# A change to a kernel

A Trainium2 kernel in raw Bass. Each change is traced through the code before it is run; then its result is given, and at the end why.

## The inputs

From the reference program:

~~~python
D_MODEL = 1024
BATCH = 1
SEQ = 512
DEPTH = 2
N_MEM = 256
N_MIXERS = 2
N_A = (DEPTH + 1) // 2
N_B = DEPTH // 2
MIX_WIDTH = D_MODEL
MEM_HEADS = 4
MEM_HEAD_DIM = MIX_WIDTH // 4 // MEM_HEADS
MEM_WIDTH = MEM_HEADS * MEM_HEAD_DIM
MIXER_WIDTH = MIX_WIDTH - MEM_WIDTH
GLA_HEADS = 4
GLA_DV = MIXER_WIDTH // GLA_HEADS
GLA_DK = GLA_DV // 2
GLA_HK = GLA_HEADS * GLA_DK
GLA_GATE_RANK = 16
GLA_GATE_TAU = 16.0
GLA_CHUNK = 64
GLA_IN = 2 * GLA_HK + MIXER_WIDTH + GLA_GATE_RANK + MEM_WIDTH + MIX_WIDTH
DIL_GROUPS = ((128, 1), (512, 4), (2048, 16))
DIL_HEADS = 6
DIL_HEAD_DIM = MIXER_WIDTH // DIL_HEADS
DIL_IN = len(DIL_GROUPS) * 3 * MIXER_WIDTH + MEM_WIDTH + MIX_WIDTH
ROPE_THETA = 500000.0
ROPE_DIM = DIL_HEAD_DIM // 4
NORM_EPS = 1e-6
CTX_LEN = 256
GRID_W = 64
HG_WIDTH = D_MODEL // 2
HG_DIM = 128
HG_HEADS = HG_WIDTH // HG_DIM
CHUNK = 64
DA_WIDTH = D_MODEL // 4
DA_HEADS = 4
DA_V = DA_WIDTH // DA_HEADS
DA_QK = DA_V // 2
Q_BLOCK = 128
FT_GROUPS = 4
def setup_inputs(seed=0):
    out = dict(first_inputs(seed))
    for name, value in second_inputs(seed + 1).items():
        if name != "x":
            out[name + "_2"] = value
    return out
def setup_inputs(seed=0):
    import zlib
    import numpy as np
    out = dict(_drawn_inputs(seed))
    spreads = {}
    factors = {'mem_norm_w': 8.0,
     'norm_w': 2.813,
     'b_gate': 2.694,
     'gla_norm_w': 5.505,
     'norm_g_2': 3.02,
     'hg_lb_logits_2': 8.0,
     'hg_onorm_2': 8.0,
     'da_subln_2': 8.0}
    for name, (base, spread) in spreads.items():
        noise = np.random.default_rng([zlib.crc32(name.encode()), seed]).standard_normal(out[name].shape)
        drawn = base * np.exp(spread * noise) if base else spread * noise
        out[name] = __import__('jax').numpy.asarray(drawn.astype(out[name].dtype))
    for name, factor in factors.items():
        out[name] = (out[name] * factor).astype(out[name].dtype)
    return out
~~~

## The kernel

This version passes the check below. Parts that the changes do not touch are left out, as marked.

~~~python
# ... lines 1 to 4 stand in the diff
import concourse.bass as bass
from concourse import mybir
F32 = mybir.dt.float32
F32R = mybir.dt.float32r
BF16 = mybir.dt.bfloat16
U16 = mybir.dt.uint16
ALU = mybir.AluOpType
ACT = mybir.ActivationFunctionType
AX = mybir.AxisListType.X
# ... lines 14 to 38 left out
        lo, hi = CW[name]
# ... lines 40 to 90 left out
        self.steps, self.count = [], Counter()
    def add(self, kind, *key):
        self.count[kind] += 1
        self.steps.append((kind, self.count[kind], key))
        return self.count[kind]
class Ring:
    def __init__(self, *aps):
        self.aps, self.until, self.busy, self.i = list(aps), [() for _ in aps], [False] * len(aps), 0
    def full(self):
        return all(self.busy)
    def take(self):
        assert not self.full()
        while self.busy[self.i % len(self.aps)]:
            self.i += 1
        j = self.i % len(self.aps)
        self.i += 1
        self.busy[j] = True
        return j, self.aps[j], self.until[j]
    def done(self, j, *points):
        self.until[j], self.busy[j] = points, False
# ... lines 111 to 113 left out
    def wait_ge(self, name, value):
        if self.met.get(name, 0) < value:
            self.met[name] = value
            self.o.wait_ge(self.sems(name), value)
    def wait_all(self, points):
        for name, value in points:
            self.wait_ge(name, value)
# ... lines 121 to 124 left out
    def activation(self, out, in_, func, **kw):
        need = ACT_SET.get(func)
        if need is not None and need != self.loaded:
            self.o.preload_act_table_set(need)
            self.loaded = need
        return self.o.activation(out, in_, func, **kw)
def interleave(jobs, width):
    live, jobs = [], list(jobs)
    while live or jobs:
        while jobs and len(live) < width:
            live.append(jobs.pop(0))
        for j in list(live):
            if next(j, "end") == "end":
                live.remove(j)
def together(lead, follow, rate, start=0):
    for _ in range(start):
        next(follow, None)
    due = 0
    for _ in lead:
        due += rate
        while due >= 1:
            due -= 1
            next(follow, None)
    for _ in follow:
        pass
class Chunk:
    def __init__(self, slot, view, ready, until, loads):
        self.slot, self.view, self.ready, self.until, self.loads = slot, view, ready, until, loads
class Proj:
    def __init__(self, out, pairs, need, until, copies, free):
        self.out, self.pairs, self.need, self.until, self.copies, self.free = out, pairs, need, until, copies, free
        self.n, self.done = 0, []
# ... lines 157 to 162 left out
        self.K, self.V, self.nt, self.q, self.dirs, self.v, self.outs, self.b = K, V, nt, q, dirs, v, outs, bufs
        self.pair, self.turn, self.prod, self.out, self.need, self.vneed = pair, turn, prod, out, need, vneed
        self.state, self.q_ready, self.steps, self.lv, self.am, self.slots = {}, {}, [], {}, {}, {}
        self.gate = None
        self.cum, self.kt, self.dec = {}, {}, {}
def build(nc, A, out, dump=None):
    with ExitStack() as ctx:
        made = {}
        def sem(name):
            if name not in made:
                made[name] = ctx.enter_context(nc.semaphore("s_" + name))
            return made[name]
        PS = ctx.enter_context(nc.psum_tensor("PS", [128, 8, 512], F32))[:, :, :]
        top = [-(-nc.sbuf_base // 32) * 32]
        def at(name, offset, cols, dt=F32):
# ... lines 178 to 185 left out
        MISC = sb("MISC", 128)
        STAT = sb("STAT", 64 * 8)
        X = sb("X", 4096)
        XC = sb("XC", 2048)
        HT = sb("HT", 8 * 768)
        WR = sb("WR", 2 * 4096)
        HNB = sb("HNB", 1024)
        EX = sb("EX", 4096)
        AR_AT = top[0]
        ARN = (nc.sbuf_usable_end - AR_AT) // 4
        AR = at("AR", AR_AT, ARN)
        XSP = nc.dram_tensor("x_spill", (128, 6144), F32, kind="Internal").ap()
        class Arena:
            def __init__(self, base=AR, size=ARN, at=0):
                self.at, self.base, self.size = at, base, size
            def get(self, cols):
                assert self.at + cols <= self.size, (self.at, cols, self.size)
                self.at += cols
                return self.base[:, self.at - cols:self.at]
# ... lines 205 to 212 left out
        MX = EX[:, 0:2048].rearrange("p (i n) -> p i n", i=2)
        hk = lambda k: HT3[:, k, :]
        xt = lambda i: X3[:, i, :] if i < 4 else XC3[:, i - 4, :]
        NBG, GNW, SUBC, LB = MISC[0:96, 0:4], MISC[:, 4:7], MISC[:, 7:9], MISC[:, 9:11]
# ... lines 217 to 228 left out
        def stat(base, size, n):
            j = 8 * (base + (n - 1) % size)
            return STAT[:, j:j + 8]
        bank = lambda b: PS[:, b, :]
        def banks(*ids):
            return Ring(*[bank(b) for b in ids])
        def pair(b):
            return PS[:, b:b + 2, :]
        P = Plan()
# ... lines 238 to 260 left out
        def proj(out_, pairs, chunk, need, until, copies, free=()):
# ... lines 262 to 278 left out
        def tok(act_k, i, chunk, c0, n, ring, need, dst, eng, scale=None, free=(), K=8):
# ... lines 280 to 284 left out
        def feat(act_k, lo, hi, chunk, c0, m, ring, need, dst, eng, scale=None, free=(), K=8):
# ... lines 286 to 317 left out
        ar = Arena()
# ... lines 319 to 321 left out
        ar = Arena()
# ... lines 323 to 326 left out
        th = norms([Norm(MX[:, i, :], [HT3], 128 * i, vec("mem_norm"), None, [("mem", 16)]) for i in range(2)])
# ... lines 328 to 383 left out
        def project_out(BRv, nb, tiles, gain, extra, wout, copy_to, need=None, after=None, taken=()):
# ... lines 385 to 422 left out
        def modulation(l, halves, mbank, tbank, halves_until=(), m_until=(), t_until=()):
            hring, mb, tb = Ring(*halves), Ring(bank(mbank)), Ring(bank(tbank))
            hring.until, mb.until, tb.until = [halves_until, halves_until], [m_until], [t_until]
            for c in range(12):
                w = load(A["w_mod_2"][l][:, 512 * c:512 * c + 512], 8, 512)
                jh, half, h_until = hring.take()
                j, m, until = mb.take()
                for p in proj(m[0:2, :], [(CV[:, k, :], w.view[:, k, :]) for k in range(8)], w, [], until,
                              [("d", half, m[0:2, :], None)], h_until):
                    yield
                mb.done(j, *p.done)
                yield
                j, t, until = tb.take()
                n = P.add("mod", l, c, half, t, until, p)
                hring.done(jh, ("mod_t", n))
                tb.done(j, ("mod_d", n))
        ar = Arena(at=first_base)
        BR1 = ar.get(4096).rearrange("p (i n) -> p i n", i=4)
        QM1 = ar.get(1024).rearrange("p (f n) -> p f n", f=2)
        qkf = ar.get(8 * 512).rearrange("p (f n) -> p f n", f=8)
        VG = ar.get(4 * 768).rearrange("p (i n) -> p i n", i=4)
        LGA = ar.get(4 * 512).rearrange("p (f n) -> p f n", f=4)
        at0 = ar.at
        GL = ar.get(512)
        WGU = ar.get(384)
# ... lines 448 to 460 stand in the diff
                jk, kh, kh_until = b["KH"].take()
                jt, kt, kt_until = b["KT"][d].take()
                js, sp, sp_until = b["SP"][d].take()
                jq, qh, qh_until = b["QH"][d].take()
                jd, dec, dec_until = b["DEC"][d].take()
                H.kt[d], H.dec[d] = kt, dec
                H.state[d] = dict(sp=sp[0:K, 0:nt * V].rearrange("p (i n) -> p i n", n=V), until=sp_until, at={})
                H.slots[d] = (jt, js, jq, jd)
                n = P.add("hp1", H, d, kh[0:K, 0:H.nt * 128], kh_until, dec, dec_until, qh[0:K, 0:nt * 128], qh_until)
                H.cum[d] = ("hp_c", n)
                yield
                n = P.add("hp2", H, d, kh[0:K, 0:128 * nt], qh[0:K, 0:128 * nt])
                H.q_ready[d] = (qh, ("hp_p", n))
                yield
                got = []
                for a in range(0, nt, 4):
                    e = min(nt, a + 4)
                    j, bk, until = H.turn.take()
                    m = P.add("hp3", H, d, a, e, kh, kt, bk, until, kt_until, ("hp_m", n))
                    H.turn.done(j, ("hp_v", m))
                    got.append(("hp_v", m))
                    yield
# ... lines 483 to 489 stand in the diff
                some = H.steps[g0:g0 + per]
                j, bk, until = H.turn.take()
                n = P.add("hp4", H, some, bk, until)
                yield
                for s_, (a, d) in enumerate(some):
                    order = H.dirs[d][3]
                    m = P.add("hp5", H, a, d, bk[0:K, V * s_:V * s_ + V], n)
                    H.state[d]["at"][order[a + 1]] = ("hp_u", m)
                    H.state[d]["last"] = ("hp_u", m)
# ... lines 499 to 506 stand in the diff
            for d in range(len(H.dirs)):
                j, xb, until = H.b["X"][d].take()
                n = P.add("hl1", H, i, d, xb, until)
                H.lv[i][d] = dict(j=j, xb=xb, exped=("hl_e", n))
        def levels_weigh(H, at_):
            i = H.outs[at_]
            for d in range(len(H.dirs)):
                n = P.add("hl2", H, i, d, H.lv[i][d])
                H.lv[i][d]["weighed"] = [("hl_p", n), ("hl_q", n)]
        def levels_multiply(H, i):
            for d in range(len(H.dirs)):
                L = H.lv[i][d]
# ... lines 519 to 522 left out
        def levels_reduce(H, i):
            H.am[i] = []
            for d in range(len(H.dirs)):
                if d:
                    yield
                L = H.lv[i][d]
                jm, M, m_until = H.b["M"].take()
# ... lines 530 to 540 left out
        def output_end(H, i, n, j, bk):
            m = P.add("hoe", H, i, bk, n)
# ... lines 543 to 548 stand in the diff
                if at_ + 1 < len(H.outs):
                    levels_begin(H, at_ + 1)
                yield
                late = i
# ... lines 553 to 558 left out
            n, j, bk = output(H, late)
            output_end(H, late, n, j, bk)
# ... lines 561 to 567 stand in the diff
        th = norms([Norm(X3[:, i, :], [HT3], 128 * i, vec("norm"), None, [("x", 16)]) for i in range(4)])
        r = banks(0, 1, 2, 3, 4, 5, 6, 7)
# ... lines 570 to 593 left out
        for h, H in enumerate(glas):
# ... lines 595 to 615 left out
        ar = Arena(at=first_base)
# ... lines 617 to 624 left out
        th = norms([Norm(X3[:, i, :], [HT3], 128 * i, vec("norm", 8), None, []) for i in range(4)])
# ... lines 626 to 632 left out
        tring = banks(5, 6)
        oring.until[0], tring.until[1] = r.until[1], r.until[0]
        SG, RT, SB, PTb = Ring(*SGs), Ring(*RTs), Ring(*SBs), Ring(*PTbs)
        sall, sall_until = PS[:, 0:3, :], [(("norm_m", 2 * P.count["norm2"]),)]
        lring.until[0] = sall_until[0]
# ... lines 638 to 667 left out
                    def late(sg=sg, jg=jg, n=n, s_=s_, i=i):
                        j, tb, until = tring.take()
                        eng = eng_of(i)
                        turn_counts["q" + eng] += 1
                        m = P.add("qturn", [sg[:, 128 * gg:128 * gg + 128] for gg in range(3)], tb, until, ("rope_d", n),
                                  QK[:, 3 * s_:3 * s_ + 3, 128 * i:128 * i + 128], eng, free)
                        SG.done(jg, ("qturn_p", m))
                        tring.done(j, ("qturn_" + eng, turn_counts["q" + eng]))
                        done.append(tring.until[j][0])
                    yield
            qk_done[h] = done
        class Att:
            pass
        def head_attend(h):
            QK, V_ = qkT[h % 2], VV[h % 2]
            for i in range(4):
# ... lines 684 to 715 left out
                j, ob, until = oring.take()
# ... lines 717 to 752 left out
        def scale_cols(ar, l, j, gc):
            cols = [ar.get(8) for _ in range(2)]
            for who in range(2):
                n = P.add("cols", cols[who], modcol(l, j, who), gc)
            return cols, ("cols", n)
        def add_normed(y, i, GV, need):
# ... lines 759 to 809 stand in the diff
            w2 = A["w_in_2"][l]
            gc = lambda j: gcol(l, j)
            ar = Arena()
            BR = ar.get(6 * 768).rearrange("p (i n) -> p i n", i=6)
            FTT = ar.get(2 * 768).rearrange("p (f n) -> p f n", f=2)
            base = ar.at
            cols, cneed = scale_cols(ar, l, 1, gc(0))
            th = norms([Norm(xt(i), [HT3], 128 * i, cols[i // 4], modcol(l, 0, i // 4), [cneed, *xneed]) for i in range(6)])
# ... lines 818 to 825 stand in the diff
                lring.until[b_] = (("norm_m", 2 * P.count["norm2"]),)
            w = load(w2[:, 2560:3072], 8, 512)
            for i in range(6):
# ... lines 829 to 836 left out
                j, tb, until = tring.take()
# ... lines 838 to 849 left out
            for who, (n, name, tiles0, off) in enumerate(((T, "k_dft", 0, 0), (TC, "k_dftc", 4, 512))):
# ... lines 851 to 863 left out
                for f in range(2):
                    j, bk, until = tring.take()
                    p = proj_now(bk[:, 0:n], [(cs64[:, 128 * c:128 * c + 128], PQ[:, c, f, 0:n]) for c in range(2)], None, ready, until,
                                 [(eng_of(f), FTT[:, f, off:off + n], bk[:, 0:n], None)])
# ... lines 868 to 875 stand in the diff
                    if b_:
                        return X[:, 768 * n:768 * n + 768] if n < 5 else XC[:, 768 * (n - 5):768 * (n - 4)]
# ... lines 878 to 898 stand in the diff
                w = load([(0, 128, w2[:, 128 * h:128 * h + 128]), (128, 128, w2[:, 1536 + 128 * h:1536 + 128 * h + 128]),
                          (256, 128, w2[:, 2048 + 128 * h:2048 + 128 * h + 128])], 8, 384)
# ... lines 901 to 923 left out
                w = load([(0, 128, w2[:, 512 + 128 * h:512 + 128 * h + 128]), (128, 128, w2[:, 1024 + 128 * h:1024 + 128 * h + 128])], 8, 256)
                yield
# ... lines 926 to 976 stand in the diff
            GV, gneed = residual_rows(ar, l, 2, gc(1))
            ON = vec("hg_onorm", l, 1)
# ... lines 979 to 990 left out
            TT = 128 * nt
# ... lines 992 to 995 left out
            HH = [k3(HR[:, 8 * TT * p_:8 * TT * (p_ + 1)], 8) for p_ in range(2)]
            xar = Arena(EX, 4096)
            cols, cneed = scale_cols(xar, l, 4, gc(2))
            tmps = [xar.get(512) for _ in range(2)]
            th = norms([Norm(xt(i), HH, 128 * i, cols[i // 4], modcol(l, 3, i // 4), [cneed]) for i in range(nt)], tmps)
# ... lines 1001 to 1098 left out
        def pe_program(e):
            mm = lambda o, l, r, start, stop: e.o.matmul(o, l, r, start=start, stop=stop, skip_group_check=True)
            def turn(bk, ins):
                for i, a in enumerate(ins):
                    m = e.o.transpose(bk[0:a.shape[1], 128 * i:128 * i + a.shape[0]], a, ident[0:a.shape[0], 0:a.shape[0]])
                return m
            def group(o, pairs):
                for i, (l, r) in enumerate(pairs):
                    m = mm(o, l, r, i == 0, i == len(pairs) - 1)
                return m
# ... lines 1109 to 1112 left out
                e.o.drain().then_inc(sem("fence"))
# ... lines 1114 to 1170 left out
            def hl3(n, H, i, d, L, until):
                k = H.dirs[d][0]
                x3 = L["xb"][0:H.K, :].rearrange("p (l n) -> p l n", l=7)
                sv = L["S"].rearrange("p b n -> p (b n)").rearrange("p (l n) -> p l n", l=8)
# ... lines 1175 to 1179 left out
            def ho(n, H, i, bk, until):
                e.wait_all(until)
                pairs = [(Am, H.v[i]) for _, Am, _ in H.am[i]]
                for _, _, ready in H.am[i]:
                    e.wait_ge(*ready)
                for d in range(len(H.dirs)):
                    if i in H.state[d]["at"]:
                        e.wait_ge(*H.state[d]["at"][i])
                        e.wait_ge(*H.q_ready[d][1])
                        pairs.append((H.q_ready[d][0][0:H.K, 128 * i:128 * i + 128], H.state[d]["sp"][:, i, :]))
                group(bk[:, 0:H.V], pairs).then_inc(sem("ho"))
            def qturn(n, ins, tb, until, ready, to, eng, free):
                e.wait_ge(*ready)
                e.wait_all(until)
                turn(tb, ins).then_inc(sem("qturn_p"))
# ... lines 1195 to 1200 left out
            def da_t(n, a, x, lo, hi, tb, until, eng):
                e.wait_ge("da_e", x)
                e.wait_all(until)
                turn(tb, [a.p[:, 128 * j:128 * j + 128] for j in range(lo, hi)]).then_inc(sem("da_t"))
            def da_o(n, a, x, groups, ob, until, to):
                e.wait_all(groups)
                e.wait_all(until)
                group(ob[:, 0:128], [(a.t[:, 128 * j:128 * j + 128], a.v[j]) for j in range(a.nk)]).then_inc(sem("da_o"))
            def rr(n, gv, cl, dg, c):
                b = (n - 1) % 2
                e.wait_ge("rr_a" if b else "rr_d", (n - 1) // 2)
# ... lines 1212 to 1233 stand in the diff
                    for sp_, (lo, hi) in enumerate(spans):
                        p = ubank[q_, sp_][1]
                        for kk in range(2):
                            k = 2 * c + kk
                            first = c == 0 and kk == 0 and not (sp_ == 1 and q_ % 2 == 1)
# ... lines 1239 to 1251 left out
            return dict(setup=setup, fence=fence, norm2=norm2, pj0=pj0, pj1=pj1, ma_s=ma_s, ma_t=ma_t, ma_o=ma_o, turn=turn_, mod=mod,
                        gl=gl, hp3=hp3, hp4=hp4, hl3=hl3, ho=ho, qturn=qturn, da_s=da_s, da_t=da_t, da_o=da_o, rr=rr, df_s=df_s,
                        df_t=df_t, df_o=df_o, up=up, dn=dn, dump=dumped(e))
        def act_program(e):
            def rstd(st, n, count, name, v):
                e.wait_ge(name, v)
                e.activation(st[:, n:2 * n], st[:, 0:n], ACT.Ln, scale=1.0 / count, bias=eps).then_inc(sem(name))
                e.wait_ge(name, v + 1)
                e.activation(st[:, n:2 * n], st[:, n:2 * n], ACT.Exp, scale=-0.5).then_inc(sem(name))
# ... lines 1261 to 1270 left out
                e.o.drain().then_inc(sem("fence"))
# ... lines 1272 to 1344 left out
            def qturn(n, ins, tb, until, ready, to, eng, free):
                if eng == "a":
# ... lines 1347 to 1349 left out
                    e.activation(to, tb[:, 0:128 * w].rearrange("p (g n) -> p g n", g=w), ACT.Copy).then_inc(sem("qturn_a"))
            def da_x(n, a):
# ... lines 1352 to 1354 left out
                e.activation(p, p, ACT.Exp, bias=st[:, 1:2], accum_out=st[:, 2:3]).then_inc(sem("da_e"))
            def da_t(n, a, x, lo, hi, tb, until, eng):
                if eng == "a":
                    e.wait_ge("da_t", n)
                    e.wait_all(a.t_until)
                    e.activation(a.t[:, 128 * lo:128 * hi], tb[:, 0:128 * (hi - lo)], ACT.Copy).then_inc(sem("da_ca"))
            def fnorm(n, i):
                st = stat(28, 4, n)
                e.activation(HNB, X3[:, i, :], ACT.Square, accum_out=st[:, 0:1]).then_inc(sem("fn_a"))
                rstd(st, 1, D, "fn_a", 3 * n - 2)
            def rr(n, gv, cl, dg, c):
                if n % 2 == 0:
                    e.wait_ge("rr_p", 4 * n)
                    e.activation(gv, bank(1), ACT.Copy).then_inc(sem("rr_a"))
            def an(n, y, x, gv, need):
                st = stat(32, 4, n)
                e.wait_all(need)
# ... lines 1372 to 1393 stand in the diff
                e.activation(kf, lg, ACT.Sigmoid, scale=-1.0).then_inc(sem("hg_s"))
                e.activation(lg, lg, ACT.Sigmoid).then_inc(sem("hg_s"))
            def hq(n, q, ready):
# ... lines 1397 to 1404 left out
            def cv(n, o, src, ready, until):
                e.wait_ge(*ready)
                e.wait_all(until)
                e.activation(o[:, 0], src, ACT.Copy).then_inc(sem("cv_a"))
# ... lines 1409 to 1414 left out
            def gt_end(n, late, a_until):
                hi, lo, v, m, _ = late
# ... lines 1417 to 1422 left out
        def dve_program(e):
            tt, ts, stt, copy = e.o.tensor_tensor, e.o.tensor_scalar, e.o.scalar_tensor_tensor, e.o.tensor_copy
# ... lines 1425 to 1468 left out
                e.o.drain().then_inc(sem("fence"))
# ... lines 1470 to 1653 left out
            def da_t(n, a, x, lo, hi, tb, until, eng):
# ... lines 1655 to 1662 left out
            def da_o(n, a, x, groups, ob, until, to):
                e.wait_ge("da_o", n)
                e.wait_ge("da_r", x)
                ts(to, ob[:, 0:128], stat(20, 8, x)[:, 3:4], None, ALU.mult).then_inc(sem("da_f"))
            def fnorm(n, i):
# ... lines 1668 to 1671 left out
            def rr_c(n, to, m, g):
                tt(to, m, g, ALU.mult).then_inc(sem("rr_c"))
            def rr(n, gv, cl, dg, c):
                e.wait_ge("rr_c", c)
                for k in range(4):
                    e.wait_ge("rr_p", 4 * (n - 1) + k - 1)
                    ts(dg[k % 2], ident, cl[:, k:k + 1], None, ALU.mult).then_inc(sem("rr_g"))
                if n % 2:
                    e.wait_ge("rr_p", 4 * n)
                    copy(gv, bank(0)).then_inc(sem("rr_d"))
            def cols(n, to, m, g):
                stt(to, m, 1.0, g, ALU.add, ALU.mult).then_inc(sem("cols"))
            def an(n, y, x, gv, need):
                st = stat(32, 4, n)
                e.wait_ge("an_a", 3 * n)
                e.wait_all(need)
# ... lines 1688 to 1717 stand in the diff
            def hg(n, lg, kf, low, onem, ready, free):
                e.wait_ge("hg_s", 2 * n - 1)
                ts(kf, kf, onem, None, ALU.mult).then_inc(sem("hg_k"))
                e.wait_ge("hg_s", 2 * n)
                ts(lg, lg, onem, low, ALU.mult, ALU.add).then_inc(sem("hg_u"))
                e.wait_ge("hg_u", n)
                ts(lg, lg, 1e-19, None, ALU.max).then_inc(sem("hg_l"))
            def cv(n, o, src, ready, until):
                e.wait_ge(*ready)
                e.wait_ge("cv_a", n)
                tt(o[:, 1], src, o[:, 0].bitcast(F32), ALU.subtract).then_inc(sem("cv_d"))
            def gt(n, v, pg, pu, up_n, until, late, a_until):
# ... lines 1730 to 1732 left out
                tt(v, v, pu, ALU.mult).then_inc(sem("gt_m"))
            def gt_end(n, late, a_until):
                hi, lo, v, m, _ = late
                e.wait_ge("gt_h", m)
                tt(lo, v, hi.bitcast(F32), ALU.subtract).then_inc(sem("gt_l"))
            def dn(n, o, ac, tk, bk, need, y, first, before):
                e.wait_ge("dn", n)
                if first:
                    copy(y, bk).then_inc(sem("dn_d"))
                else:
                    e.wait_ge("dn_d", before)
# ... lines 1744 to 1750 stand in the diff
            def fence(n):
                e.o.drain().then_inc(sem("fence"))
                e.wait_ge("fence", 4 * n)
            def hp2(n, H, d, kh, qh):
                e.wait_ge("hp_x", n)
                tt(qh, H.q, qh, ALU.mult).then_inc(sem("hp_p"))
# ... lines 1757 to 1765 left out
        def sp_program(e):
            def setup(n):
                for to, src in CONST_LOADS:
                    e.o.dma_start(to, src).then_inc(sem("const"), 16)
                e.o.dma_start(MX, A["mem"].rearrange("o (i p) n -> p (o i) n", p=128)).then_inc(sem("mem"), 16)
                e.o.dma_start(X3, A["x"].rearrange("o (i p) n -> p (o i) n", p=128)).then_inc(sem("x"), 16)
                e.o.dma_start(XC3, A["ctx_2"].rearrange("o (i p) n -> p (o i) n", p=128)).then_inc(sem("xc"), 16)
# ... lines 1773 to 1776 left out
            def ld(n, name, to, src, fences, need):
# ... lines 1778 to 1783 left out
            def store(n, fences):
# ... lines 1785 to 1787 left out
                e.wait_ge("dump", 16 * P.count["dump"])
# ... lines 1789 to 1793 left out
        rows = {"mem_norm": A["mem_norm_w"].rearrange("(a n) -> a n", n=128),
# ... lines 1795 to 1808 left out
        CONST_LOADS += [(LAMR[:, 128 * l:128 * l + 128],
                         A["da_lambda_2"][l:l + 1].rearrange("o a n -> o (a n)").broadcast_to([128, 128])) for l in range(2)]
        CONST_N = 16 * len(CONST_LOADS)
# ... lines 1812 to 1818 stand in the diff
            for kind, n, key in P.steps:
                if kind in handlers:
# ... lines 1821 to 1824 left out
def kernel(**inputs):
# ... lines 1826 to 1830 left out
    arrays, A = {}, {}
    for name in _INS:
        a = _np.ascontiguousarray(inputs[name])
        arrays[f"in_{name}"] = a
        A[name] = nc.dram_tensor(f"in_{name}", a.shape, _mybir.dt.from_np(a.dtype), kind="ExternalInput").ap()
    for name, a in zip(("k_const", "k_dft", "k_dftc", "k_mask"), shape_tables()):
        arrays[name] = a
        A[name] = nc.dram_tensor(name, a.shape, _mybir.dt.from_np(a.dtype), kind="ExternalInput").ap()
# ... lines 1839 to 1842 left out
~~~

## The check

Each version is built for the chip and then run in the instruction-level simulator with its race detector on. The run must end, and the outputs must be finite and agree with the reference within bounds. A version can fail by a data race, a semaphore race, a deadlock, NaN or inf, wrong values, a read of memory that it has not written, or a refusal by the build. The simulator fills memory that was never written with NaN and refuses most reads of bytes that still belong to an earlier tile.

## Change 1, to the kernel above

~~~diff
--- before.py
+++ after.py
@@ -1,4 +1,5 @@
 import math
+import itertools
 from collections import Counter
 from contextlib import ExitStack
 import numpy as np
@@ -448,13 +449,16 @@
         TMP = ar.get(2 * 512).rearrange("p (f n) -> p f n", f=2)
         PBs, PTs = [ar.get(256) for _ in range(4)], [ar.get(256) for _ in range(4)]
         ar.at = at0
-        def rec_bufs(ar, K, V, nt, nd, mask):
+        def rec_bufs(K, V, nt, nd, mask, early, late):
             TT = 128 * nt
-            both = dict(X=[Ring(*[ar.get(7 * 128) for _ in range(2)]) for _ in range(nd)], KH=Ring(ar.get(TT)),
-                        M=Ring(*[ar.get(1024) for _ in range(2)]), A=Ring(*[ar.get(128) for _ in range(2 * nd)]),
-                        mask=ar.get(512 * nd).bitcast(BF16), mask_need=mask)
-            return [dict(both, KT=[Ring(ar.get(K * nt)) for _ in range(nd)], SP=[Ring(ar.get(nt * V)) for _ in range(nd)],
-                         QH=[Ring(ar.get(TT)) for _ in range(nd)], DEC=[Ring(ar.get(8)) for _ in range(nd)]) for _ in range(2)]
+            def own(get):
+                return dict(KT=[Ring(get(K * nt)) for _ in range(nd)], SP=[Ring(get(nt * V)) for _ in range(nd)],
+                            QH=[Ring(get(TT)) for _ in range(nd)], DEC=[Ring(get(8)) for _ in range(nd)])
+            both = dict(KH=Ring(early(TT)), mask=early(512 * nd).bitcast(BF16), mask_need=mask)
+            first = own(early)
+            both.update(X=[Ring(*[late(7 * 128) for _ in range(2)]) for _ in range(nd)], M=Ring(*[late(1024) for _ in range(2)]),
+                        A=Ring(*[late(128) for _ in range(2 * nd)]))
+            return [dict(both, **first), dict(both, **own(late))]
         def prepare(H):
             K, V, nt, b = H.K, H.V, H.nt, H.b
             for d, (k, lg, rev, order) in enumerate(H.dirs):
@@ -483,7 +487,6 @@
                 b["KH"].done(jk, ("hp_t", m))
                 H.state[d]["kt_ready"] = got[-1]
                 H.steps += [(a, d) for a in range(nt - 1)]
-            levels_begin(H, 0)
             H.steps.sort()
             per = 512 // V
             for g0 in range(0, len(H.steps), per):
@@ -499,8 +502,6 @@
                     b["KT"][d].done(H.slots[d][0], ("hp_g", n))
                     b["DEC"][d].done(H.slots[d][3], ("hp_u", m))
                 H.turn.done(j, ("hp_u", m))
-            levels_weigh(H, 0)
-            yield
         def levels_begin(H, at_):
             i = H.outs[at_]
             H.lv[i] = {}
@@ -543,6 +544,8 @@
             H.out.done(j, ("hoe", m))
         def recur(H):
             late = None
+            levels_begin(H, 0)
+            levels_weigh(H, 0)
             for at_, i in enumerate(H.outs):
                 levels_multiply(H, i)
                 end = (late, *output(H, late)) if late is not None else None
@@ -561,7 +564,7 @@
             for d in range(len(H.dirs)):
                 H.b["SP"][d].done(H.slots[d][1], ("ho", n))
                 H.b["QH"][d].done(H.slots[d][2], ("ho", n))
-        gb = rec_bufs(ar, 96, 192, 4, 1, ("mask", 16))
+        gb = rec_bufs(96, 192, 4, 1, ("mask", 16), Arena(at=ar.at + 5768).get, ar.get)
         n = P.count["fence"]
         P.add("ld", "mask", gb[0]["mask"].bitcast(U16), A["k_mask"][:, 0:1024], n, ())
         P.add("ld", "wgu", WGU[0:16, :], A["w_gate_up"].rearrange("o a n -> (o a) n"), n, ())
@@ -759,51 +762,42 @@
             P.add("an", y, xt(i), GV[:, 0 if i < 4 else 1, :], need)
         arp = con("arope").rearrange("p (c i a n) -> p c i a n", c=2, i=4, a=2)
         cs64 = con("cs64")
-        RATE = (1.05, 1.35)
+        RATE, FILL = ((1.2, 1.05, 1.05, 1), (0.8, 1.35, 1.35, 1)), ((0.4, 0.75), (0, 0.9))
         xneed = [("xc", 16)]
         spilled = [0]
-        def attention_stage(l, both, nt, QKT, DV, BR):
-            sring, tring = Ring(pair(0), pair(2)), banks(4, 5)
-            PA, PTb = Ring(*PAs), Ring(*PTds)
-            def job(i, h):
-                lat = i < 4
-                a = Att()
-                a.keys, a.nk, a.l = ([(0, 512), (512, 768)] if lat else [(512, 768)]), (6 if lat else 2), l
-                while PA.full() or PTb.full():
-                    yield
-                jp, a.p, a.p_until = PA.take()
-                jt, a.t, a.t_until = PTb.take()
-                a.n = []
-                for m_ in range(2):
-                    while sring.full():
-                        yield
-                    j, s_, until = sring.take()
-                    f, o = h // 2, (h % 2) * 64 + 32 * m_
-                    sv = s_.rearrange("p b n -> p (b n)")
-                    n = P.add("df_s", sv, [(QKT[o:o + 32, f, 128 * i:128 * i + 128], QKT[o:o + 32, 2 + f, lo:hi]) for lo, hi in a.keys], until)
-                    yield
-                    a.n.append(P.add("df_x", a, m_, sv, n))
-                    sring.done(j, ("df_e", a.n[-1]))
-                yield
-                n = P.add("df_w", a)
-                yield
-                for lo in range(0, a.nk, 4):
-                    hi = min(a.nk, lo + 4)
-                    j, tb, until = tring.take()
-                    m = P.add("df_t", a, lo, hi, tb, until, n)
-                    tring.done(j, ("df_c", m))
-                yield
-                k0 = 0 if lat else 4
-                j, ob, until = tring.take()
-                n = P.add("df_o", a, [DV[:, k0 + j_, 64 * h:64 * h + 64] for j_ in range(a.nk)], ob, until, m)
-                tring.done(j, ("df_y", n))
-                PTb.done(jt, ("df_o", n))
-                yield
-                n = P.add("df_q", a, n)
-                yield
-                n = P.add("df_f", a, n, BR[:, i, 512 + 64 * h:576 + 64 * h])
-                PA.done(jp, ("df_f", n))
-            return [job(i, h) for i in range(nt) for h in range(4)]
+        def attention_stage(l, tiles, QKT, DV, BR, PAs, PTds, SQ, fill):
+            def finish(a):
+                P.add("df_t", a)
+                fill(a.i)
+                P.add("df_o", a)
+                if a.h == 3:
+                    P.add("df_q", a, SQ)
+            last, ended = None, None
+            for i in tiles:
+                for h in range(4):
+                    a = Att()
+                    a.i, a.h, a.l = i, h, l
+                    a.spans, a.k0, a.nk = ([(0, 512), (512, 768)], 0, 6) if i < 4 else ([(512, 768)], 4, 2)
+                    n = P.count["df_s"]
+                    a.p, a.t = PAs[n % 2], PTds[n % 2]
+                    f, o = h // 2, (h % 2) * 64
+                    a.q = [QKT[o + 32 * m:o + 32 * m + 32, f, 128 * i:128 * i + 128] for m in range(2)]
+                    a.k = [QKT[o + 32 * m:o + 32 * m + 32, 2 + f, :] for m in range(2)]
+                    a.v = [DV[:, a.k0 + j, 64 * h:64 * h + 64] for j in range(a.nk)]
+                    a.o, a.rows = BR[:, i, 512 + 64 * h:576 + 64 * h], BR[:, i, 512:768]
+                    P.add("df_s", a)
+                    P.add("df_x", a)
+                    fill(i)
+                    P.add("df_w", a)
+                    if last:
+                        finish(last)
+                    fill(i)
+                    if ended:
+                        P.add("df_f", ended)
+                    ended = last if last and last.h == 3 else None
+                    last = a
+            finish(last)
+            P.add("df_f", last)
         for l in range(2):
             both = l == 0
             nt = 6 if both else 4
@@ -818,8 +812,9 @@
             U = ar.get(6 * 256).rearrange("p (i n) -> p i n", i=6)
             QKT = ar.get(4 * 768).rearrange("p (f n) -> p f n", f=4)
             DV = ar.get(6 * 256).rearrange("p (i n) -> p i n", i=6)
+            PAs, PTds = [ar.get(1536) for _ in range(2)], [ar.get(768) for _ in range(2)]
+            early_at = ar.at
             SG, RT = Ring(*[ar.get(512) for _ in range(2)]), Ring(*[ar.get(1024) for _ in range(2)])
-            PAs, PTds = [ar.get(1536) for _ in range(3)], [ar.get(768) for _ in range(3)]
             PQ = ar.get(2 * 2 * 512).rearrange("p (c f n) -> p c f n", c=2, f=2)
             lring, tring = banks(0, 1, 2, 3), banks(4, 5)
             for b_ in range(4):
@@ -868,8 +863,13 @@
                     tring.done(j, *p.done)
                 pq_until = (("pj", p.n),)
             fence()
-            da = attention_stage(l, both, nt, QKT, DV, BR)
-            ar.at = base
+            n = P.count["fence"]
+            P.add("ld", "spill", XSP[:, 0:4096], X, n, ())
+            spilled[0] += 16
+            if both:
+                P.add("ld", "spill", XSP[:, 4096:6144], XC, n, ())
+                spilled[0] += 16
+            ends, ar.at = ar.size, base
             sets = []
             for b_ in range(2):
                 def get(n, b_=b_):
@@ -878,21 +878,25 @@
                     return EX[:, 768 * n:768 * n + 768] if n < 5 else ar.get(768)
                 t6 = [get(n) for n in range(7)]
                 sets.append((t6[0], t6[1:3], t6[3:5], t6[5].rearrange("p (i n) -> p i n", i=6), t6[6].rearrange("p (i n) -> p i n", i=6)))
-            set_until = [(), ()]
-            hb = rec_bufs(ar, 128, 128, 6, 2, ("mask", 16 * (l + 2)))
+            set_until = [(), (("spill", spilled[0]),)]
+            early, beside = Arena(at=early_at), Arena(at=ar.at, size=early_at)
+            def late(cols):
+                return (beside if beside.at + cols <= early_at else early).get(cols)
+            hb = rec_bufs(128, 128, 6, 2, ("mask", 16 * (l + 2)), early.get, late)
+            SQ = AR[:, early.at - 256:early.at]
+            P.add("ld", "mask", hb[0]["mask"].bitcast(U16), A["k_mask"], n, ())
             spans = [(0, 512), (512, 768)]
-            started = set()
             prr = banks(6, 7)
             hpair, hturn, hout = Ring(pair(0), pair(2)), banks(4), banks(5)
             heads = []
             for h in range(4):
                 QF, KF, LG, VH, GH = sets[h % 2]
                 H = Head(128, 128, 6, QF, [(KF[0], LG[0], 0, [4, 5, 0, 1, 2, 3]), (KF[1], LG[1], 1, [5, 4, 3, 2, 1, 0])],
-                         [VH[:, i, :] for i in range(6)], list(range(nt)), hb[h % 2], hpair, hturn, None, hout, [], [])
+                         [VH[:, i, :] for i in range(6)], list(range(nt)), hb[h % 2], hpair, hturn if h else prr, None, hout, [], [])
                 H.to = [BR[:, i, 128 * h:128 * h + 128] for i in range(nt)]
                 H.gate = [GH[:, i, :] for i in range(nt)]
                 heads.append(H)
-            def project(h, w2=w2, both=both, l=l, sets=sets, heads=heads, prr=prr, started=started, th=th, set_until=set_until):
+            def project(h, prep=iter(()), w2=w2, both=both, l=l, sets=sets, heads=heads, prr=prr, th=th, set_until=set_until):
                 QF, KF, LG, VH, GH = sets[h % 2]
                 H = heads[h]
                 free = set_until[h % 2]
@@ -926,51 +930,46 @@
                 for d in range(2):
                     P.add("hl", LG[d], n - 1 + d)
                 H.need += [("hl", P.count["hl"]), ("hg_k", n), ("hq", nq)] + ([] if both else [("qzero", P.count["qzero"])])
-                prep = prepare(H)
                 for i in range(6):
                     j, bk, until = prr.take()
                     p = proj_now(bk[:, 0:256], [(hk(k)[:, 128 * i:128 * i + 128], w.view[:, k, :]) for k in range(8)], w, th, until,
                                  [("a", VH[:, i, :], bk[:, 0:128], None), ("a", GH[:, i, :], bk[:, 128:256], None)], free)
                     prr.done(j, *p.done)
-                    if h:
-                        next(prep)
-                        if i % 3 == 2:
-                            next(prep)
+                    next(prep, None)
+                    if i % 3 == 2:
+                        next(prep, None)
                     yield
                 H.vneed += [p.done[-1]]
                 P.add("hv", GH.rearrange("p i n -> p (i n)"), p.done[-1])
                 H.gneed = ("hv", P.count["hv"])
-                started.add(h)
-                if h == 0:
-                    yield
                 yield from prep
             def main(h, heads=heads, set_until=set_until):
                 yield from recur(heads[h])
                 set_until[h % 2] = (("hoe", P.count["hoe"]), ("ho", P.count["ho"]), ("hl_p", P.count["hl2"]), ("hl_q", P.count["hl2"]))
-            first = project(0)
-            def ahead():
-                while 0 not in started:
-                    next(first)
-                    yield
-            interleave(da[:3] + [ahead()] + da[3:], 4)
+            filling = itertools.chain(project(0), prepare(heads[0]), project(1))
+            due = [0]
+            def fill(i, filling=filling, due=due, l=l):
+                due[0] += FILL[l][i < 4]
+                while due[0] >= 1:
+                    due[0] -= 1
+                    next(filling, None)
+            attention_stage(l, [4, 5, 0, 1, 2, 3] if both else [0, 1, 2, 3], QKT, DV, BR, PAs, PTds, SQ, fill)
+            for _ in filling:
+                pass
             fence()
-            n = P.count["fence"]
-            P.add("ld", "mask", hb[0]["mask"].bitcast(U16), A["k_mask"], n, ())
-            P.add("ld", "spill", XSP[:, 0:4096], X, n, ())
-            P.add("ld", "spill", XSP[:, 4096:6144], XC, n, ())
-            spilled[0] += 32
-            set_until[1] = (("spill", spilled[0]),)
-            interleave([first], 1)
-            def later_mod(set_until=set_until, prr=prr):
-                return modulation(1, [EX[0:2, 512 * i:512 * i + 512] for i in range(2)], 6, 7, set_until[0], prr.until[0], prr.until[1])
+            def later_mod(prr=prr):
+                return modulation(1, [HNB[0:2, 512:1024], XC[0:2, 1536:2048]], 6, 7, (), prr.until[0], prr.until[1])
+            follow = [itertools.chain(prepare(heads[1]), later_mod() if both else ()),
+                      project(2, prepare(heads[2])), project(3, prepare(heads[3])), iter(())]
             for h in range(4):
-                follow = project(h + 1) if h < 3 else later_mod() if both else iter(())
-                together(main(h), follow, RATE[l], 1)
+                together(main(h), follow[h], RATE[l][h], 1)
             fence()
             n = P.count["fence"]
             P.add("ld", "spill", X, XSP[:, 0:4096], n, (("spill", spilled[0]),))
-            P.add("ld", "spill", XC, XSP[:, 4096:6144], n, ())
-            spilled[0] += 32
+            spilled[0] += 16
+            if both:
+                P.add("ld", "spill", XC, XSP[:, 4096:6144], n, ())
+                spilled[0] += 16
             xneed = [("spill", spilled[0])]
             ar.at = base
             Y = ar.get(6 * 1024).rearrange("p (i n) -> p i n", i=6)
@@ -1212,22 +1211,23 @@
                 for k in range(4):
                     e.wait_ge("rr_g", 4 * (n - 1) + k + 1)
                     mm(bank(b)[:, 128 * k:128 * k + 128], ones, dg[k % 2], True, True).then_inc(sem("rr_p"))
-            def df_s(n, sv, pairs, until):
-                e.wait_all(until)
-                c = 0
-                for q, k in pairs:
-                    w = k.shape[1]
-                    m = e.o.matmul(sv[:, c:c + w], q, k, start=True, stop=True)
-                    c += w
+            def df_s(n, a):
+                e.wait_ge("df_e", 2 * (n - 1))
+                for lo, hi in a.spans:
+                    b = 0 if lo == a.spans[0][0] else 1
+                    for m_ in range(2):
+                        m = e.o.matmul(bank(2 * m_ + b)[:, 0:hi - lo], a.q[m_], a.k[m_][:, lo:hi], start=True, stop=True)
                 m.then_inc(sem("df_s"))
-            def df_t(n, a, lo, hi, tb, until, w):
-                e.wait_ge("df_w", w)
-                e.wait_all(until)
-                turn(tb, [a.p[:, 128 * j:128 * j + 128] for j in range(lo, hi)]).then_inc(sem("df_t"))
-            def df_o(n, a, vals, ob, until, c):
-                e.wait_ge("df_c", c)
-                e.wait_all(until)
-                group(ob[:, 0:64], [(a.t[:, 128 * j:128 * j + 128], vals[j]) for j in range(a.nk)]).then_inc(sem("df_o"))
+            def df_t(n, a):
+                e.wait_ge("df_w", n)
+                e.wait_ge("df_c", n - 1)
+                e.wait_ge("df_y", n - 1)
+                for lo in range(0, a.nk, 4):
+                    m = turn(bank(4 + lo // 4), [a.p[:, 128 * j:128 * j + 128] for j in range(lo, min(a.nk, lo + 4))])
+                m.then_inc(sem("df_t"))
+            def df_o(n, a):
+                e.wait_ge("df_c", n)
+                group(bank(5)[:, 256:320], [(a.t[:, 128 * j:128 * j + 128], a.v[j]) for j in range(a.nk)]).then_inc(sem("df_o"))
             def up(n, o, c, HH, ubank, spans, need):
                 e.wait_all(need)
                 for q_ in range(4):
@@ -1372,22 +1372,23 @@
                 e.wait_ge("an_y", n - 4)
                 e.activation(HNB, y, ACT.Square, accum_out=st[:, 0:1]).then_inc(sem("an_a"))
                 rstd(st, 1, D, "an_a", 3 * n - 2)
-            def df_x(n, a, m_, sv, s):
-                st = stat(36, 8, a.n[0])
-                e.wait_ge("df_m", n)
-                e.wait_all(a.p_until)
-                e.activation(a.p[:, 768 * m_:768 * m_ + 128 * a.nk], sv[:, 0:128 * a.nk], ACT.Exp, bias=st[:, m_:m_ + 1],
-                             scale=32.0 ** -0.5, accum_out=st[:, 2 + m_:3 + m_]).then_inc(sem("df_e"))
-            def df_t(n, a, lo, hi, tb, until, w):
+            def df_x(n, a):
+                st = stat(36, 8, n)
+                e.wait_ge("df_t", n - 2)
+                for m_ in range(2):
+                    e.wait_ge("df_m", 2 * n - 1 + m_)
+                    sv = PS[:, 2 * m_:2 * m_ + 2, :].rearrange("p b n -> p (b n)")[:, 0:128 * a.nk]
+                    e.activation(a.p[:, 768 * m_:768 * m_ + 128 * a.nk], sv, ACT.Exp, bias=st[:, m_:m_ + 1], scale=32.0 ** -0.5,
+                                 accum_out=st[:, 2 + m_:3 + m_]).then_inc(sem("df_e"))
+            def df_t(n, a):
                 e.wait_ge("df_t", n)
-                e.wait_all(a.t_until)
-                e.activation(a.t[:, 128 * lo:128 * hi], tb[:, 0:128 * (hi - lo)], ACT.Copy).then_inc(sem("df_c"))
-            def df_q(n, a, o):
-                st = stat(44, 8, n)
-                e.wait_ge("df_y", o)
-                e.wait_ge("df_f", n - 8)
-                e.activation(a.p[:, 64:128], a.p[:, 0:64], ACT.Square, accum_out=st[:, 0:1]).then_inc(sem("df_q"))
-                rstd(st, 1, 64, "df_q", 3 * n - 2)
+                e.wait_ge("df_o", n - 2)
+                for lo in range(0, a.nk, 4):
+                    hi = min(a.nk, lo + 4)
+                    m = e.activation(a.t[:, 128 * lo:128 * hi], bank(4 + lo // 4)[:, 0:128 * (hi - lo)], ACT.Copy)
+                m.then_inc(sem("df_c"))
+            def df_q(n, a, sq):
+                rstd(stat(44, 8, n), 4, 64, "df_q", 4 * n - 2)
             def hg(n, lg, kf, low, onem, ready, free):
                 e.wait_ge(*ready)
                 e.wait_all(free)
@@ -1688,30 +1689,36 @@
                 stt(y, y, st[:, 1:2], gv, ALU.mult, ALU.mult).then_inc(sem("an_y"))
                 e.wait_ge("an_y", n)
                 tt(x, x, y, ALU.add)
-            def df_x(n, a, m_, sv, s):
-                st = stat(36, 8, a.n[0])
-                e.wait_ge("df_s", s)
-                e.wait_ge("df_w", AN_W[id(a)] - 4)
-                e.o.tensor_reduce(st[:, m_:m_ + 1], sv[:, 0:128 * a.nk], AX, ALU.max).then_inc(sem("df_v"))
-                e.wait_ge("df_v", n)
-                ts(st[:, m_:m_ + 1], st[:, m_:m_ + 1], -(32.0 ** -0.5), None, ALU.mult).then_inc(sem("df_m"))
+            def df_x(n, a):
+                st = stat(36, 8, n)
+                e.wait_ge("df_s", n)
+                for m_ in range(2):
+                    sv = PS[:, 2 * m_:2 * m_ + 2, :].rearrange("p b n -> p (b n)")[:, 0:128 * a.nk]
+                    e.o.tensor_reduce(st[:, m_:m_ + 1], sv, AX, ALU.max).then_inc(sem("df_v"))
+                    e.wait_ge("df_v", 2 * n - 1 + m_)
+                    ts(st[:, m_:m_ + 1], st[:, m_:m_ + 1], -(32.0 ** -0.5), None, ALU.mult).then_inc(sem("df_m"))
             def df_w(n, a):
-                st = stat(36, 8, a.n[0])
-                e.wait_ge("df_e", a.n[1])
+                st = stat(36, 8, n)
+                e.wait_ge("df_e", 2 * n)
                 e.o.reciprocal(st[:, 4:6], st[:, 2:4]).then_inc(sem("df_r"))
-                e.wait_ge("df_r", 3 * n - 2)
-                ts(st[:, 5:6], st[:, 5:6], LB[:, a.l:a.l + 1], None, ALU.mult).then_inc(sem("df_r"))
-                e.wait_ge("df_r", 3 * n - 1)
+                e.wait_ge("df_r", 2 * n - 1)
                 p0, p1 = a.p[:, 0:128 * a.nk], a.p[:, 768:768 + 128 * a.nk]
-                ts(p1, p1, st[:, 5:6], None, ALU.mult).then_inc(sem("df_r"))
-                e.wait_ge("df_r", 3 * n)
+                ts(p1, p1, st[:, 5:6], LB[:, a.l:a.l + 1], ALU.mult, ALU.mult).then_inc(sem("df_r"))
+                e.wait_ge("df_r", 2 * n)
                 stt(p0, p0, st[:, 4:5], p1, ALU.mult, ALU.subtract).then_inc(sem("df_w"))
-            def df_o(n, a, vals, ob, until, c):
+            def df_o(n, a):
                 e.wait_ge("df_o", n)
-                copy(a.p[:, 0:64], ob[:, 0:64]).then_inc(sem("df_y"))
-            def df_f(n, a, q, to):
-                e.wait_ge("df_q", 3 * q)
-                ts(to, a.p[:, 0:64], stat(44, 8, q)[:, 1:2], None, ALU.mult).then_inc(sem("df_f"))
+                copy(a.o, bank(5)[:, 256:320]).then_inc(sem("df_y"))
+            def df_q(n, a, sq):
+                st = stat(44, 8, n)
+                e.wait_ge("df_y", 4 * n)
+                tt(sq, a.rows, a.rows, ALU.mult).then_inc(sem("df_q"))
+                e.wait_ge("df_q", 4 * n - 3)
+                e.o.tensor_reduce(st[:, 0:4], sq.rearrange("p (h n) -> p h n", h=4), AX, ALU.add).then_inc(sem("df_q"))
+            def df_f(n, a):
+                e.wait_ge("df_q", 4 * n)
+                v = a.rows.rearrange("p (h n) -> p h n", h=4)
+                tt(v, v, stat(44, 8, n)[:, 4:8].unsqueeze(2).broadcast_to([128, 4, 64]), ALU.mult)
             def qzero(n, q, free):
                 e.wait_all(free)
                 e.o.memset(q, 0.0).then_inc(sem("qzero"))
@@ -1744,7 +1751,7 @@
                     tt(y, y, bk, ALU.add).then_inc(sem("dn_d"))
             return dict(setup=setup, fence=fence, norm1=norm1, norm2=norm2, pj1=pj1, ma_x=ma_x, ma_t=ma_t, ma_f=ma_f, ga=ga, turn=turn_, mod=mod,
                         gl=gl, hp1=hp1, hp2=hp2, hp5=hp5, hl1=hl1, hl2=hl2, hl4=hl4, hoe=hoe, rope_d=rope_d, rope_a=rope_a, qturn=qturn,
-                        da_x=da_x, da_t=da_t, da_o=da_o, fnorm=fnorm, rr_c=rr_c, rr=rr, cols=cols, an=an, df_x=df_x, df_w=df_w, df_o=df_o,
+                        da_x=da_x, da_t=da_t, da_o=da_o, fnorm=fnorm, rr_c=rr_c, rr=rr, cols=cols, an=an, df_x=df_x, df_w=df_w, df_o=df_o, df_q=df_q,
                         df_f=df_f, qzero=qzero, hg=hg, cv=cv, gt=gt, gt_end=gt_end, dn=dn, dump=dumped(e))
         def pool_program(e):
             tt = e.o.tensor_tensor
@@ -1812,7 +1819,6 @@
         lbw = [SC[:, 128 + 8 * i:136 + 8 * i].rearrange("p (d a) -> p d a", d=2) for i in range(6)]
         LAM_AT, LB_AT = (8, 12), 17
         DEC_N = {(id(k_[0]), k_[1]): n_ for kind, n_, k_ in P.steps if kind == "hp1"}
-        AN_W = {id(k_[0]): n_ for kind, n_, k_ in P.steps if kind == "df_w"}
         for engine, wrap, program in ((nc.tensor, Queue, pe_program), (nc.scalar, ActQueue, act_program),
                                       (nc.vector, Queue, dve_program), (nc.gpsimd, Queue, pool_program), (nc.sync, Queue, sp_program)):
             handlers = program(wrap(engine, sem))
~~~

### Trace

**Step 1, the hunks.**
- Import of `itertools`.
- `rec_bufs` splits into `early` and `late` getters. The first `own` set, KH and mask come early; X, M, A and the second set come late.
- `prepare` loses `levels_begin`, `levels_weigh` and a yield; `recur` gains both.
- The GLA `gb` uses `Arena(at=ar.at + 5768).get` and `ar.get`.
- `attention_stage` is rewritten: scores in banks 0-3, transposes in 4 and 5, output in `bank(5)[:, 256:320]`, SQ scratch, and `fill`.
- PAs and PTds drop to two each, before `early_at`.
- Spill moves before attention; XC spills only if `both`.
- Head 0's turn ring is `prr`. `project` takes `prep`. `later_mod` moves to `follow[0]`, with halves in HNB and XC.
- The df handlers on PE, ACT and DVE are rewritten; `AN_W` goes.

**Step 2, GLA space.** With K=96, V=192, nt=4, nd=1, late takes X 1792, M 2048, A 256, KT 384, SP 768, QH 512, DEC 8 = 5768. Early starts exactly there and takes 512+512+384+768+512+8 = 2696. The total of 8464 equals the old one. The old layout already put X and KH over GL, WGU, TMP and PBs (at0 to at0+3968), and `prepare` used both. The own sets now begin at 4096, past 3968. X, M and A are first written in `recur`, later than before for X. The callers at 595-615 are left out.

**Step 3, second-half space.** `base` is 4608+1536 = 6144. Then cols 16, U 1536, QKT 3072, DV 1536, PAs 3072, PTds 1536 give `early_at` = base+10768. Set 0's VH and GH take base..base+1536, over cols and U only. QKT starts at base+1552, so `project(0)` during attention spares it. U was last needed before the fence.
`beside` holds base+1536..base+10768 = 9232 columns. X 3584, M to 5632, A to 6144, KT to 7680, SP to 9216. Each QH (768) fails the test and goes to `early`. DEC 8+8 ends at exactly 9232.
Early holds 768+1024+4624+1536 = 7952, ending at base+18720. The old layout was 1536+3584+768+2048+512+1024+9248 = 18720 as well, so the end is unchanged.

**Step 4, who owns SQ?** `AR[:, early.at - 256:early.at]` is the tail of the second late QH, used by heads 1 and 3. `prepare(heads[1])` sits in `follow[0]`, after the second `fence()`. The late buffers in `beside`, over QKT, DV, PAs and PTds, are likewise first used by `recur` or `prepare(heads[1])` after that fence.

**Step 5, scores.** For n=1, `df_s` waits 0 on `df_e`. The matmuls go to banks 0, 2, 1, 3 for a latent tile and only to banks 0 and 2 for a context tile: the two row groups never share a bank. DVE waits `df_s` 1, reduces bank 0 (banks 0-1 for a latent tile), waits `df_v` 1 and issues `df_m` 1, then `df_v` 2 and `df_m` 2. ACT waits `df_m` 1 and 2, giving `df_e` 2. At n=2, `df_s` waits 2. ACT on banks 0-1 beside DVE on banks 2-3 meets no bank in common. At n=24 the wait is 46; l=1 continues at n=25 with 48. The counts hold.

**Step 6, can p or t be overwritten early?** `PAs[n % 2]` returns after two. ACT waits `df_t` n-2; that transpose waited `df_w` n-2, the last DVE access. Step `df_t` n-2 is emitted in trip n-1, before `df_x` n. For t, `e.wait_ge("df_o", n - 2)` covers the reader. Only the last ACT copy increments; the Trainium skill, "PSUM — Partial Sum Buffer", calls the ScalarE queue strict FIFO.

**Step 7, banks 4 and 5.** `df_t` n waits `df_c` n-1 and `df_y` n-1, so ACT's and DVE's reads are over. `df_o` waits `df_c` n before writing bank 5 beside the transposes. Its start flag clears bits only, and nothing there accumulates any longer. With nk=2 only bank 4 is transposed into. No conflict appears.

**Step 8, `df_q` increments.** Per row DVE gives 4n-3 and 4n-2; ACT's `rstd(..., 4n-2)` gives 4n-1 and 4n. Could DVE's 4n+1 arrive before ACT's? `df_q` is emitted in the next row's h=0 trip and `df_f` in its h=1 trip, which waits `df_q` 4n. The next `df_q` is later. The last row ends with `finish(last)` then `df_f`. `df_y` 4n matches four heads. All waits in the attention stage look to earlier steps, to the other engine's part of the same step or to the same engine's own earlier instruction, so no cycle. Columns `st[:, 4:8]` are what `rstd` writes with n=4.

**Step 9, DVE operands.** `ts(p1, p1, st[:, 5:6], LB[...], mult, mult)` has two fp32 pointer scalars, which the VectorE page allows when dtypes agree. `df_f` broadcasts four columns over 64; its output has no increment, but a fence follows. The arithmetic stays p0·r0 − p1·r1·λ, then RMS over 64.

**Step 10, spill.** For l=0: 32 stored, 64 restored. For l=1: 80, then 96. `set_until[1]` asks for the full total, so no partial fill satisfies it. `project(1)` reads it as `free` before writing X and XC. At l=1 XC is lost, but only latent tiles are updated afterwards.

**Step 11, banks 6 and 7 in the filling.** `project(0)`, `prepare(heads[0])` and `project(1)` run in sequence on `prr`, which carries `hp_v` and `hp_u` points. Attention leaves 6 and 7 alone. Later heads use bank 4 for turns, after the fence.

**Step 12, modulation before `project(2)`.** `later_mod` makes private rings over 6 and 7, and `prr.until` never learns of them. Does PE write bank 7 while DVE still reads the last `mod` result? Bank 6 is closed: the final `mod` turn needs the copied half. For bank 7, `together(..., 1)` advances `project(2)` once first. Should that emit a matmul into bank 7, nothing printed orders it after `mod_d` 12. The second load in `project` is followed by `yield`; whether the first is, line 901 is left out. If it is, `main(1)` first emits `hl2`, a DVE step after the last `mod`, and `hl3`, whose operands DVE weighs. That would order later PE writes. This stays open.

**Step 13, remaining order.** The first `next` of `project(2)` follows all of `main(0)`, so `free` is the new `set_until[0]`. Likewise for `project(3)`. The halves in XC 1536:2048 lie outside set 1's 0:1536 and are spilled; whether a head handler touches HNB 512:1024 is not printed. In `project(2)`, eight prep yields cover both directions' transposes, and `hp4` follows `vneed`.

**Step 14, weighing.** No certain fault was found. The possible one is a race on bank 7 between modulation and `project(2)`. The riskiest new access otherwise is SQ inside a head buffer, closed by its falling in the late QH and by the fence before `prepare(heads[1])`. The forecast is a pass, with a race as the main alternative.

Verdict before the run: it passes the check (chance of passing: 69 in 100).

### Result

The version failed with a data race.

~~~text
PsumBankConflict: PSUM bank conflict (core 0): DVE READ(PS) and the earlier PE WRITE(PS) both use PSUM bank 7, partitions 0-31, and nothing orders them: the earlier instruction is PE instruction #3298 and engine DVE is only synchronized with PE instructions through #3294.
Prior Instruction I-4314 :  PE Matmult out=[dt.float32@PS_set+3584:[[4096, 128], [1, 512]]] in=[dt.float32@HT_57_set+2304:[[6144, 128], [1, 512]], dt.float32@WR_58_set+1280:[[8192, 128], [1, 128]]] start_tensor_calc=False stop_tensor_calc=False tile_size=(128, 128) tile_position=(0, 0) 
Current Instruction I-18576 : DVE TensorTensor wait:S[s_mod_t]>=24 out=[dt.float32@MOD_52_set+184:[[192, 128], [1, 8]]] in=[dt.float32@PS_set+3584:[[4096, 128], [1, 8]], dt.float32@BMOD_51_set+92:[[96, 128], [1, 4], [0, 2]]] op=AluOpType.add  update:S[s_mod_d]++1
~~~

## Trying a fix

Step 12 found this. PE instruction #3298 writes bank 7 for `project(2)`, while DVE's last modulation read, waiting `s_mod_t` 24, is ordered only after PE #3294. `prr.until` must carry `mod_d` 24, and `later_mod` is where the borrowed banks are returned.

~~~diff
--- before.py
+++ after.py
@@ -959,5 +959,6 @@
             fence()
             def later_mod(prr=prr):
-                return modulation(1, [HNB[0:2, 512:1024], XC[0:2, 1536:2048]], 6, 7, (), prr.until[0], prr.until[1])
+                yield from modulation(1, [HNB[0:2, 512:1024], XC[0:2, 1536:2048]], 6, 7, (), prr.until[0], prr.until[1])
+                prr.until[:] = [(("mod_d", P.count["mod"]),)] * 2
             follow = [itertools.chain(prepare(heads[1]), later_mod() if both else ()),
                       project(2, prepare(heads[2])), project(3, prepare(heads[3])), iter(())]
~~~

The first user of each ring bank in `project(2)` now waits for `mod_d` 24, whose DVE step is emitted earlier, so no cycle arises. The generator reads `prr.until` later, but `prepare(heads[1])` turns through bank 4 and leaves that ring alone. At l=1 nothing changes. What remains is a fault hidden behind this one, in later heads, the restores or the left-out handlers that use HNB; a pass is likelier. Chance of passing: 81 in 100.

The patched version passed the check.

The run confirms that no reported race or other failure remains; the patched version was not run on a chip. It cures the fault: PE now waits for the last `mod_d` before either bank is reused. For bank 6 the last copy of `m` would suffice, so that entry asks for more than needed. Nothing of the change is given up. No other place to mend shows in the printed lines.

## Why change 1 failed

A ring orders the reuse of its own banks only. `modulation` records its readers in private rings, while `project` takes the same banks from `prr`, so the last reader's point has to be carried across unless a fence or another wait already orders the first write after it. Before the change `later_mod()` ran beside `main(3)`, with no projection after it before `fence()`.

A chip would be exposed too: by the PSUM page, such a meeting in one bank and quadrant raises `PSUM_COLLISION` and mostly gives the reader wrong data.

The trace in hindsight. Step 12 found the place, saying `prr.until` "never learns of them", and then left it open. Step 14 forecast a pass all the same.

The only ground for safety was `main(1)` emitting `hl2` and `hl3` before the write, and step 12 itself made that depend on a `yield` in line 901, which is not printed. `together` runs `for _ in range(start): next(follow, None)` first, with start 1, so part of `project(2)` is emitted before anything of `main(1)`. The message suggests that this part holds the matmuls: #3295 to #3298 are four PE instructions, as many as k=0 to k=3 need, which leaves no room for those of `hl3` after #3294. No printed wait makes that part safe.

Two details of step 12 were also wrong. The last value is not `mod_d` 12: the message shows `s_mod_t` >= 24, so this is the twelfth chunk of a second modulation. And `main(1)` first emits `hl1`, from `levels_begin(H, 0)`, before `hl2`.

In step 2, GL, WGU, TMP and PBs end at `at0` + 2944; the 3968 includes the PTs, and the old X and KH ended at `at0` + 2304. The space totals of step 3 and the spill counts of step 10 recount correctly.

To carry over. When a stage with its own rings over shared PSUM banks is moved ahead of another user of those banks, check that its last reader's point reaches the ring that the next user takes from, or that a fence or another wait orders the next user's first write after that read. An accidental order through other steps should not close the question unless it covers the first write.
